# A change to a kernel

A Trainium2 kernel in Tile. Each change is traced through the code before it is run; then its result is given, and at the end why.

## The inputs

From the reference program:

~~~python
D_MODEL = 1024
BATCH = 1
SEQ = 512
DEPTH = 2
HEAD_DIM = 64
A_HEADS = 4
DILATED_PATTERNS = ((128, 1), (512, 4), (2048, 16))
WIN_BLOCK = 64
B_HEADS = 8
MLA_Q_LORA = 384
MLA_KV_LORA = 256
MLA_NOPE = 64
MLA_ROPE = 32
MLA_V = 64
ROPE_THETA = 10000.0
C_HEADS = 4
DIFF_QK = 32
DIFF_V = 64
D_FF = 2816
QUERY_BLOCK = 128
EPS = 1e-6
NEG_INF = -1e30
A_COLS = 3 * A_HEADS * HEAD_DIM
B_COLS = MLA_Q_LORA + MLA_KV_LORA + MLA_ROPE
C_COLS = 2 * (C_HEADS * 2 * DIFF_QK) + C_HEADS * DIFF_V
N_IN = A_COLS + B_COLS + C_COLS
D_MIX = A_HEADS * HEAD_DIM + B_HEADS * MLA_V + C_HEADS * DIFF_V
kernel_name = "hybrid_dilated_mla_diff_macaron_encoder"
_drawn_inputs = setup_inputs
def setup_inputs(seed: int = 0) -> dict:
    key = jax.random.key(seed)
    ks = iter(jax.random.split(key, 32))
    f32 = jnp.float32
    def dense(shape, fan_in):
        return jax.random.normal(next(ks), shape, f32) * (fan_in ** -0.5)
    def gain(shape):
        return 1.0 + 0.02 * jax.random.normal(next(ks), shape, f32)
    return {
        "x": jax.random.normal(next(ks), (BATCH, SEQ, D_MODEL), f32),
        "positions": jnp.broadcast_to(jnp.arange(SEQ, dtype=jnp.int32), (BATCH, SEQ)),
        "ffn1_norm": gain((DEPTH, D_MODEL)),
        "ffn1_w_gate": dense((DEPTH, D_MODEL, D_FF), D_MODEL),
        "ffn1_w_up": dense((DEPTH, D_MODEL, D_FF), D_MODEL),
        "ffn1_w_down": dense((DEPTH, D_FF, D_MODEL), D_FF),
        "mix_norm": gain((DEPTH, D_MODEL)),
        "w_in": dense((DEPTH, D_MODEL, N_IN), D_MODEL),
        "mla_q_norm": gain((DEPTH, MLA_Q_LORA)),
        "mla_w_uq": dense((DEPTH, MLA_Q_LORA, B_HEADS * (MLA_NOPE + MLA_ROPE)), MLA_Q_LORA),
        "mla_kv_norm": gain((DEPTH, MLA_KV_LORA)),
        "mla_w_ukv": dense((DEPTH, MLA_KV_LORA, B_HEADS * (MLA_NOPE + MLA_V)), MLA_KV_LORA),
        "diff_lambda_q1": 0.1 * jax.random.normal(next(ks), (DEPTH, DIFF_QK), f32),
        "diff_lambda_k1": 0.1 * jax.random.normal(next(ks), (DEPTH, DIFF_QK), f32),
        "diff_lambda_q2": 0.1 * jax.random.normal(next(ks), (DEPTH, DIFF_QK), f32),
        "diff_lambda_k2": 0.1 * jax.random.normal(next(ks), (DEPTH, DIFF_QK), f32),
        "diff_head_norm": gain((DEPTH, DIFF_V)),
        "w_out": dense((DEPTH, D_MIX, D_MODEL), D_MIX),
        "ffn2_norm": gain((DEPTH, D_MODEL)),
        "ffn2_w_gate": dense((DEPTH, D_MODEL, D_FF), D_MODEL),
        "ffn2_w_up": dense((DEPTH, D_MODEL, D_FF), D_MODEL),
        "ffn2_w_down": dense((DEPTH, D_FF, D_MODEL), D_FF),
        "final_norm": gain((D_MODEL,)),
    }
def setup_inputs(seed=0):
    import zlib
    import numpy as np
    out = dict(_drawn_inputs(seed))
    spreads = {}
    factors = {'ffn1_norm': 4.17,
     'mix_norm': 2.944,
     'mla_q_norm': 8.0,
     'mla_kv_norm': 8.0,
     'diff_lambda_k2': 4.032,
     'diff_head_norm': 5.375,
     'ffn2_norm': 5.408,
     'final_norm': 2.741}
    for name, (base, spread) in spreads.items():
        noise = np.random.default_rng([zlib.crc32(name.encode()), seed]).standard_normal(out[name].shape)
        drawn = base * np.exp(spread * noise) if base else spread * noise
        out[name] = __import__('jax').numpy.asarray(drawn.astype(out[name].dtype))
    for name, factor in factors.items():
        out[name] = (out[name] * factor).astype(out[name].dtype)
    return out
~~~

## The kernel

This version passes the check below. Parts that the changes do not touch are left out, as marked.

~~~python
import heapq
import math
from contextlib import ExitStack
from functools import partial
import numpy as np
import concourse.bass as bass
import concourse.tile as tile
from concourse import mybir
F32 = mybir.dt.float32
F32R = mybir.dt.float32r
I32 = mybir.dt.int32
AF = mybir.ActivationFunctionType
ALU = mybir.AluOpType
AX = mybir.AxisListType
P = 128
D = 1024
S = 512
DEPTH = 2
DFF = 2816
# ... lines 20 to 26 stand in the diff
CUT = 288
A_SLOPE = [2.0 ** -(2 * i + 1) for i in range(4)]
C_SLOPE = [2.0 ** -(2 * i + 2) for i in range(4)]
BIG = 3.0e38
G_F1, G_MIX, G_F2, G_FIN, G_Q, G_KV, G_DH = 0, 16, 32, 48, 56, 62, 66
NG = 68
C_ID, C_BONES, C_ONES, C_INV, C_SGN, C_CSC, C_ASC = 0, 128, 256, 384, 385, 386, 388
NCONST = 390
class Base:
    def __init__(self, pool, shape, dtype, name, n):
        self.pool, self.shape, self.dtype, self.name, self.n = pool, list(shape), dtype, name, n
        self.log = []
        self.users = 0
        self.tile = self.place = None
class View:
    def __init__(self, base, box, shape, cuts, plain=True):
        self.base, self.box, self.shape, self.cuts, self.plain = base, box, shape, cuts, plain
    def __getitem__(self, idx):
        if not isinstance(idx, tuple):
            idx = (idx,)
        box, shape = list(self.box), []
        dim = 0
        for d, n in enumerate(self.shape):
            i = idx[d] if d < len(idx) else slice(None)
            if isinstance(i, int):
                lo, hi = i, i + 1
            else:
                lo, hi, _ = i.indices(n)
                shape.append(len(range(*i.indices(n))))
            if self.plain:
                a = self.dims[d] if hasattr(self, "dims") else d
                box[a] = (box[a][0] + lo, box[a][0] + hi)
        v = View(self.base, box, shape, self.cuts + [lambda t: t[idx]], self.plain)
        if self.plain:
            dims = self.dims if hasattr(self, "dims") else list(range(len(self.shape)))
            v.dims = [a for d, a in enumerate(dims) if not (d < len(idx) and isinstance(idx[d], int))]
            if any(isinstance(i, slice) and i.step not in (None, 1) for i in idx):
                v.plain = False
        return v
    def _same(self, cut, shape=None, plain=None):
        v = View(self.base, self.box, self.shape if shape is None else shape, self.cuts + [cut],
                 self.plain if plain is None else plain)
# ... lines 69 to 71 left out
    def bitcast(self, dt):
        return self._same(lambda t: t.bitcast(dt))
    def rearrange(self, pattern, shape, **kw):
        return self._same(lambda t: t.rearrange(pattern, **kw), shape, False)
    def broadcast_to(self, shape):
        return self._same(lambda t: t.broadcast_to(shape), shape, False)
    def real(self):
        t = self.base.tile
        for c in self.cuts:
            t = c(t)
        return t
    def free(self):
        n = 1
# ... lines 85 to 90 stand in the diff
def overlap(a, b):
    return all(x[0] < y[1] and y[0] < x[1] for x, y in zip(a, b))
class Engine:
    def __init__(self, rec, name, nc_eng):
        self.rec, self.name, self.nc_eng = rec, name, nc_eng
    def __getattr__(self, what):
        fn = getattr(self.nc_eng, what)
        def record(*args, after=(), **kw):
            return self.rec.add(self.name, what, fn, args, kw, after)
        return record
SETS = {AF.Silu: 1, AF.Exp: 2, AF.Ln: 2, AF.Sin: 3}
HOP = {("PE", "ACT"): 140, ("PE", "DVE"): 140, ("ACT", "DVE"): 70, ("DVE", "ACT"): 70, ("ACT", "PE"): 205, ("DVE", "PE"): 200,
       ("POOL", "PE"): 90, ("ACT", "POOL"): 155, ("DVE", "POOL"): 145, ("POOL", "ACT"): 15, ("POOL", "DVE"): 15}
class Recorder:
    def __init__(self, nc, pools, sizes, window):
        self.nc = nc
        self.pools, self.sizes, self.window = pools, sizes, window
        self.ops = []
        self.n = 0
        self.hold = {}
        self.tensor = Engine(self, "PE", nc.tensor)
        self.vector = Engine(self, "DVE", nc.vector)
        self.scalar = Engine(self, "ACT", nc.scalar)
        self.gpsimd = Engine(self, "POOL", nc.gpsimd)
        self.sync = Engine(self, "DMA", nc.sync)
    def tile(self, pool, shape, dtype, name):
        self.n += 1
        b = Base(pool, shape, dtype, f"{name}_{self.n}", self.n)
        return View(b, [(0, s) for s in shape], list(shape), [])
    def cost(self, eng, what, args, kw, out):
        n = out.free() if isinstance(out, View) else 1
        psum = any(isinstance(a, View) and a.base.pool == "psum" for a in args[1:])
# ... lines 123 to 126 left out
        if eng == "DVE":
            if what in ("tensor_copy", "tensor_scalar") and not psum:
# ... lines 129 to 131 left out
            return 65 + 1.05 * n + (64 if any(isinstance(a, View) and a.free() == 1 for a in args[1:]) else 0), 60
        if eng == "ACT":
            if what == "preload_act_table_set":
                return 1283, 0
            t = (55 if psum else 95) + 0.835 * n
# ... lines 137 to 145 stand in the diff
        o.prio, o.hold = o.idx, self.hold
        views = [a for a in list(args) + list(kw.values()) if isinstance(a, View)]
        out = args[0] if args and isinstance(args[0], View) else None
        o.writes = [v for v in (out, kw.get("accum_out")) if v is not None]
        if eng == "DMA" and out is None:
            out = next(iter(views))
        o.reads = [v for v in views if not any(v is w for w in o.writes)] + list(after)
        o.dur, o.lat = self.cost(eng, what, args, kw, out)
        o.func = 2 if what == "preload_act_table_set" else SETS.get(args[2], 0) if what == "activation" else 0
        deps = set()
        for v in o.reads:
            for i, box, w in v.base.log:
                if w and overlap(box, v.box):
                    deps.add(i)
        for v in o.writes:
            for i, box, w in v.base.log:
                if overlap(box, v.box):
                    deps.add(i)
# ... lines 164 to 166 left out
        for v in o.reads:
            v.base.log.append((o.idx, v.box, False))
        for v in o.writes:
            inside = lambda box: all(y[0] <= x[0] and x[1] <= y[1] for x, y in zip(box, v.box))
            v.base.log = [e for e in v.base.log if not inside(e[1])] if v.plain else v.base.log
            v.base.log.append((o.idx, v.box, True))
        o.deps = deps
        self.ops.append(o)
        return o
    def spans(self):
        first, last = {}, {}
# ... lines 178 to 181 left out
        load = {p: np.zeros(len(self.ops) + 1, np.int32) for p in self.sizes}
# ... lines 183 to 187 left out
    def schedule(self):
# ... lines 189 to 192 left out
        for o in ops:
            waits[o.idx] = len(o.deps)
            for i in o.deps:
                outs[i].append(o.idx)
        load, first, last = self.spans()
# ... lines 198 to 200 left out
        left = {}
# ... lines 202 to 205 left out
        done = [False] * len(ops)
        oldest = 0
        table = 0
        order = []
        for o in ops:
            if not waits[o.idx]:
# ... lines 212 to 214 left out
        while nleft:
            while releases and releases[0][0] <= t:
                _, k, pool, n = heapq.heappop(releases)
# ... lines 218 to 299 left out
        return order
    def issue(self):
        for o in self.schedule():
            for b in o.bases.values():
                if b.tile is None:
                    kw = {} if b.place is None else {"tag": f"{b.pool}{b.place}"}
                    b.tile = self.pools[b.pool].tile(b.shape, b.dtype, name=b.name, **kw)
            real = lambda a: a.real() if isinstance(a, View) else a
            o.fn(*[real(a) for a in o.args], **{k: real(a) for k, a in o.kw.items()})
def slowly(steps, n):
    for _ in steps:
        for _ in range(n):
            yield
def finish(steps):
    while True:
# ... lines 315 to 318 left out
class Kern:
    def __init__(self, ctx, tc, io, out):
        self.nc = tc
        self.io = io
        self.out = out
        self.n = 0
        self.nd, self.ba = [], [[] for _ in range(4)]
        self.running = []
    def name(self, s):
        self.n += 1
        return f"{s}_{self.n}"
    def slot(self, s, dt=F32, parts=P):
# ... lines 331 to 341 stand in the diff
        return self.nc.tile("psum", [P, S], F32, s)
    def col(self, s, n=1):
        return self.nc.tile("small", [P, n], F32, s)
    def start(self, steps):
        self.running.append(steps)
    def tick(self):
        for g in list(self.running):
            if next(g, 1):
                self.running.remove(g)
    def ticking(self, steps):
        for _ in steps:
            self.tick()
    def settle(self):
        while self.running:
# ... lines 356 to 367 stand in the diff
    def load_piece(self, n):
# ... lines 369 to 380 stand in the diff
            nc.gpsimd.dma_start(t[:, 1], b[0], accum_op=ALU.add)
        elif kind == "b":
            nc.sync.dma_start(t[:, 1], b[3])
        else:
            nc.sync.dma_start(t[:, 0], b[2])
            nc.gpsimd.dma_start(t[:, 0], b[3], accum_op=ALU.add)
            nc.sync.dma_start(t[:, 1], b[1])
        return t
    def split_piece(self, n):
        nc = self.nc
# ... lines 391 to 419 stand in the diff
        mm = partial(self.nc.tensor.matmul, **kw)
        mm(ps, a[0], b[0], start=first, stop=False)
        mm(ps, a[0], b[1], start=False, stop=False)
        mm(ps, a[1], b[0], start=False, stop=last)
    class Norm:
        pass
    def norm_chunk(self, nm, src, gain, last):
        nc = self.nc
        lo = None
        if gain is not None and nm.fold:
            self.start(self.norm_fold(nm, src, gain, nm.n))
            nm.n += 1
        elif gain is not None:
            lo = self.norm_split(nm, src, gain)
        sq = self.slot("sq")
        nc.scalar.activation(sq, src, AF.Square)
# ... lines 436 to 438 left out
        if nm.acc is None:
            nm.acc = sq
        else:
            nc.gpsimd.tensor_tensor(nm.acc, nm.acc, sq, ALU.add)
# ... lines 443 to 447 left out
    def norm_split(self, nm, src, gain):
        nc = self.nc
        hi, lo = self.pair("xg")
        nc.scalar.activation(hi, src, AF.Copy, scale=gain)
        nm.xg.append((hi, lo))
        return lambda: nc.vector.scalar_tensor_tensor(lo, src, gain, hi.bitcast(F32), ALU.mult, ALU.subtract)
    def norm_fold(self, nm, src, gain, m):
        nc = self.nc
        left, right = slice(0, HS), slice(HS, S)
        g = self.slot("xg")
        nm.xg[m] = g
        nc.scalar.activation(g, src, AF.Copy, scale=gain)
# ... lines 460 to 481 left out
        t, fac, g1 = nm.t[m], nm.fac[m], nm.xg[m]
# ... lines 483 to 493 left out
        nc.scalar.copy(h, t34)
        if not nm.plain:
            nc.vector.tensor_tensor(vl, g, vh.bitcast(F32), ALU.subtract)
        yield
        nc.vector.tensor_tensor(l2, t[:, right], h2.bitcast(F32), ALU.subtract)
        nc.vector.tensor_tensor(l, t34, h.bitcast(F32), ALU.subtract)
        fac["21"], fac["22"] = (vh[:, left], vl[:, left]), (vh[:, right], vl[:, right])
        fac["T3"], fac["T4"] = (h[:, left], l[:, left]), (h[:, right], l[:, right])
    def new_norm(self, dim=D, table=False, fold=False):
        nm = Kern.Norm()
        nm.fold, nm.fac, nm.t, nm.plain, nm.n = fold, {}, {}, None, 0
        nm.xg, nm.acc, nm.r, nm.rc, nm.dim, nm.table = {} if fold else [], None, None, None, dim, table
        return nm
    def rstd_steps(self, acc, ones, dim, parts=P):
        nc = self.nc
        hi, lo = self.pair("ss")
        nc.scalar.copy(hi, acc)
        yield
        nc.vector.scalar_tensor_tensor(lo, acc, EPS * dim / parts, hi.bitcast(F32), ALU.add, ALU.subtract)
        yield
        ps = self.ps("ssq")
        nc.tensor.matmul(ps, ones, hi, start=True, stop=False)
        nc.tensor.matmul(ps, ones, lo, start=False, stop=True)
        yield
        y = self.slot("y")
        nc.scalar.activation(y, ps, AF.Ln, scale=1.0 / dim)
        nc.scalar.activation(y, y, AF.Exp, scale=-0.5)
        yield
        t = self.slot("nt")
        nc.vector.scalar_tensor_tensor(t, y, -0.5, y, ALU.mult, ALU.mult)
        nc.vector.scalar_tensor_tensor(t, ps, 1.0 / dim, t, ALU.mult, ALU.mult)
        r = self.slot("r")
# ... lines 526 to 532 stand in the diff
            yield
            (eng or nc.vector).tensor_tensor(lo, src, hi.bitcast(F32), ALU.subtract)
        else:
            nc.scalar.activation(hi, src, AF.Copy, scale=scale)
            yield
            nc.vector.scalar_tensor_tensor(lo, src, scale, hi.bitcast(F32), ALU.mult, ALU.subtract)
        return hi, lo
    def rcol_steps(self, nm):
        nc = self.nc
        while nm.r is None:
# ... lines 543 to 545 left out
        ps = self.ps("rc")
# ... lines 547 to 551 left out
        nm.rc = c
    def setup(self, blocks):
        nc, io = self.nc, self.io
        warm = self.slot("warm")
        nc.vector.memset(warm, 0.0)
        ps = self.ps("warm")
        for n in (S, S, P):
            nc.tensor.matmul(ps[:, 0:n], warm[:, 0:P], warm[:, 0:n], start=True, stop=True)
        self.gains = nc.tile("keep", [P, NG], F32, "gains")
# ... lines 561 to 573 stand in the diff
            nc.sync.dma_start(x[k], io["xT"][:, k, :])
            if k == 0:
                nc.sync.dma_start(self.gains, io["gains"])
            g = self.gains_cols(G_F1, k)
            xh, xl = self.pair("xg")
            nc.scalar.activation(xh, x[k], AF.Copy, scale=g)
# ... lines 580 to 588 stand in the diff
        self.cst = cst
        rep = nc.tile("keep", [P, 256], F32R, "rep")
        nc.vector.tensor_copy(rep, cst[:, C_BONES:C_BONES + 256])
        self.bones = rep[:, 0:P]
        self.ones = rep[:, P:2 * P]
        for k in range(KD):
            self.start(self.norm_chunk(nm, x[k], None, k == KD - 1))
        def fold():
# ... lines 597 to 599 left out
        self.start(fold())
        return nm
    def setup_angles(self):
        nc, io = self.nc, self.io
        cst = self.cst
        self.posr = nc.tile("keep", [P, S], I32, "posr")
        nc.sync.dma_start(self.posr, io["pos"].partition_broadcast(P))
        self.posc = nc.tile("keep", [P, QC], I32, "posc")
        nc.sync.dma_start(self.posc, io["posc"])
        ang = self.slot("ang")
        nc.vector.tensor_copy(ang, self.posr)
        nc.vector.tensor_scalar(ang, ang, cst[:, C_INV:C_INV + 1], None, ALU.mult)
        kk = self.slot("kk")
        magic = 1.5 * 2.0 ** 23
        nc.vector.tensor_scalar(kk, ang, 1.0 / (2 * math.pi), magic, ALU.mult, ALU.add)
        nc.vector.tensor_scalar(kk, kk, magic, None, ALU.subtract)
        c1 = 6.28125
        c2 = float(np.float32(np.floor((2 * math.pi - c1) * 2.0 ** 21) / 2.0 ** 21))
        c3 = 2 * math.pi - c1 - c2
        for c in (c1, c2, c3):
            nc.vector.scalar_tensor_tensor(ang, kk, -c, ang, ALU.mult, ALU.add)
        lim = 3.1415925
        nc.vector.tensor_scalar(ang, ang, lim, -lim, ALU.min, ALU.max)
        self.sinT = nc.tile("keep", [P, S], F32, "sinT")
        self.cosT = nc.tile("keep", [P, S], F32, "cosT")
# ... lines 625 to 628 left out
        nc.vector.tensor_scalar(self.cosT, kk, -2.0, 1.0, ALU.mult, ALU.add)
    def setup_bias(self, q):
        nc = self.nc
        d, f, nd = self.slot("di", I32), self.slot("df"), self.slot("nd")
        nc.gpsimd.tensor_tensor(d, self.posr, self.posc[:, q:q + 1].broadcast_to([P, S]), ALU.subtract)
# ... lines 634 to 637 left out
        t = nc.tile("dram", [P, S], F32, f"nd{q}")
        nc.sync.dma_start(t, nd)
        self.nd.append(t)
        for h in range(4):
            b = self.slot("bi")
            nc.sync.dma_start(b, self.io["lncm"][h, :, q, :])
            yield
            nc.gpsimd.tensor_tensor(b, b, nd, ALU.add)
            t = nc.tile("dram", [P, S], F32, f"ba{h}_{q}")
            nc.sync.dma_start(t, b)
            self.ba[h].append(t)
    def setup_all(self):
        self.setup_angles()
        for q in range(QC):
            yield
# ... lines 653 to 701 stand in the diff
        self.product(pss[0], w[0], nm.plain, range(KD - 1), 0, KD - 1)
        w.append(self.weight())
# ... lines 704 to 729 stand in the diff
        nc.vector.tensor_tensor(lo, t, hi.bitcast(F32), ALU.subtract)
    def down_steps(self, nm, m, ps, x, after):
        nc = self.nc
        t = self.slot("dt")
        nc.vector.scalar_tensor_tensor(t, ps, 0.5, nm.r, ALU.mult, ALU.mult)
        nc.vector.tensor_tensor(x, x, t, ALU.add)
        if after is None:
            nc.sync.dma_start(self.xd[m], x)
            return
        self.x[m] = x
        yield
# ... lines 741 to 754 stand in the diff
            x = {}
            def load_x(m):
                if m < KD:
                    x[m] = self.slot("x")
                    nc.sync.dma_start(x[m], xs[m])
            load_x(0)
            load_x(1)
            for m in range(KD):
                load_x(m + 2)
                if final and half == 1 and m == KD - 1:
                    self.x[m] = x[m]
# ... lines 766 to 774 stand in the diff
        c = slice(qc * P, (qc + 1) * P)
        for i, (q, k) in enumerate(terms):
            self.nc.tensor.matmul(ps, q[:, c], k, start=i == 0, stop=i == len(terms) - 1)
        return ps
    def stack(self, s, parts):
        t = self.slot(s, F32R)
        n = 0
        for src in parts:
            m = src.shape[0]
            self.nc.sync.dma_start(t[n:n + m].bitcast(F32), src.bitcast(F32))
            n += m
        return t[0:n]
    def biased_max(self, ps, bias, scale):
        p, nm = self.slot("p"), self.col("nm")
        self.nc.vector.tensor_tensor_reduce(p, ps, bias, -scale, BIG, ALU.add, ALU.min, accum_out=nm)
        return p, p, nm, -1.0
    def plain_max(self, ps):
        nm = self.col("nm")
        self.nc.vector.tensor_reduce(nm, ps, AX.X, ALU.max, negate=True)
        return None, ps, nm, 1.0
    def exp(self, e):
        p, src, nm, scale = e
        if p is None:
            p = self.slot("p")
        s = self.col("s")
        self.nc.scalar.activation(p, src, AF.Exp, bias=nm, scale=scale, accum_out=s)
        return p, s
    def new_pt(self):
        return (self.bigt("pth", [P, QC, S], F32R), self.bigt("ptl", [P, QC, S], F32R))
    def turn(self, u, pt):
        nc = self.nc
        ps = self.ps("tr")
# ... lines 807 to 811 left out
    def turned_hi(self, u):
        hi, lo, src = u["t"]
        self.nc.scalar.copy(hi, src)
    def turned_lo(self, u):
        hi, lo, src = u["t"]
# ... lines 817 to 819 left out
        ps = self.ps("av")
# ... lines 821 to 829 left out
    def put_v(self, v, kc, ps, rc):
        nc = self.nc
        src = ps.rearrange("p (a e c) -> p a e c", [P, 2, 2, 64], e=2, c=64)
        dst = v[:, :, kc, :].rearrange("p a (f c) -> p a f c", [P, 2, 4, 64], f=4)
        hi = dst[:, :, 0:4:3, :]
        lo = dst[:, :, 1:3, :]
        nc.scalar.activation(hi, src, AF.Copy, scale=rc)
# ... lines 837 to 840 left out
    def mix_blocks(self, l):
        io = self.io
# ... lines 843 to 851 left out
    def project(self, nm, act, cols=P):
        w = self.weight()
        ps = self.ps("pj")
# ... lines 855 to 875 left out
        hi, lo = self.pair(s)
# ... lines 877 to 900 left out
    def mix(self, l, nm, after):
        nc, io = self.nc, self.io
# ... lines 903 to 905 left out
        def stack_c(t, side):
            def act(x):
                hl = yield from self.split_steps(x, "cs", self.cst[:, C_CSC + t:C_CSC + t + 1] if side == "q" else None)
# ... lines 909 to 915 left out
        def stack_a(t, side):
            def act(x):
                hl = yield from self.split_steps(x, "as", self.cst[:, C_ASC + t:C_ASC + t + 1] if side == "q" else None)
# ... lines 919 to 964 left out
        def fill():
# ... lines 966 to 1019 left out
        def head_a(h):
            def load(u):
# ... lines 1022 to 1027 left out
        def head_c(h):
            pr, odd = divmod(h, 2)
            def load(u):
# ... lines 1031 to 1062 left out
        def prep_pair(pr):
# ... lines 1064 to 1070 left out
            qe = self.slot("qe")
# ... lines 1072 to 1078 left out
            ke = self.slot("ke")
            nc.vector.tensor_tensor(ke, ps, nkv.r, ALU.mult)
            sq, sk = self.split_steps(qe, "qe", eng=nc.gpsimd), self.split_steps(ke, "ke", eng=nc.gpsimd)
# ... lines 1082 to 1084 left out
            qe, ke = finish(sq), finish(sk)
# ... lines 1086 to 1102 left out
        def post(u):
            kind, pr = u["pair"]
# ... lines 1105 to 1121 left out
            into = None
            if kind == "b":
                if pr % 2 == 0:
                    bt["mx"] = self.bigt("mx", [P, 2, 2, S], F32R)
                into = bt["mx"][:, pr % 2, 0], bt["mx"][:, pr % 2, 1]
            mixed[k] = yield from self.split_steps(o, "mx", eng=None if kind == "c" else nc.gpsimd, into=into)
        pairs = [("c", 0), ("c", 1), ("a", 0), ("a", 1)] + [("b", i) for i in range(4)]
        units = []
        for kind, pr in pairs:
# ... lines 1131 to 1137 left out
        at = lambda j: units[j] if 0 <= j < n else None
# ... lines 1139 to 1175 left out
        order = T["order"]
# ... lines 1177 to 1191 left out
            ps = self.ps("po")
# ... lines 1193 to 1199 left out
    def run(self):
        nc, g = self.nc, self.gains_cols
        blocks = []
        self.slow = set()
# ... lines 1204 to 1208 left out
        nm = self.setup(blocks)
# ... lines 1210 to 1218 left out
        for l in range(DEPTH):
# ... lines 1220 to 1225 left out
            if l + 1 < DEPTH:
# ... lines 1227 to 1230 left out
    def finale(self, nm):
        nc = self.nc
        last = KD - 1
        gain = [self.gains_cols(G_FIN, k) for k in range(KD)]
        sums = []
        halves = [slice(0, CUT), slice(CUT, S)]
        def after(m):
            sq = self.slot("sq")
# ... lines 1239 to 1241 left out
            if m:
                (nc.gpsimd if m < last - 2 else nc.vector).tensor_tensor(sums[0], sums[0], sq, ALU.add)
            else:
                sums.append(sq)
            if m == last - 2:
                nc.scalar.preload_act_table_set("natural_log_exp_and_others", after=[sq])
            if m == last - 1:
                yield
                hi, lo = self.pair("ss")
                nc.scalar.copy(hi, sums[0])
                nc.vector.scalar_tensor_tensor(lo, sums[0], EPS * D / P, hi.bitcast(F32), ALU.add, ALU.subtract)
                yield
                sums[:] = [self.ps("ssq") for _ in halves]
                for ps, hv in zip(sums, halves):
# ... lines 1256 to 1270 stand in the diff
                nc.vector.scalar_tensor_tensor(t[:, hv], ps[:, hv], 0.5, nm.r[:, hv], ALU.mult, ALU.mult)
                nc.vector.tensor_tensor(x[:, hv], x[:, hv], t[:, hv], ALU.add)
                nc.scalar.activation(sq[:, hv], x[:, hv], AF.Square)
                nc.tensor.matmul(ssq[:, hv], self.cst[:, C_ONES:C_ONES + P], sq[:, hv], start=False, stop=True)
                nc.scalar.activation(y[:, hv], ssq[:, hv], AF.Ln, scale=1.0 / D)
                nc.scalar.activation(y[:, hv], y[:, hv], AF.Exp, scale=-0.5)
                nc.vector.scalar_tensor_tensor(nt[:, hv], y[:, hv], -0.5, y[:, hv], ALU.mult, ALU.mult)
                nc.vector.scalar_tensor_tensor(nt[:, hv], ssq[:, hv], 1.0 / D, nt[:, hv], ALU.mult, ALU.mult)
                nc.vector.scalar_tensor_tensor(r[:, hv], nt[:, hv], 1.5, y[:, hv], ALU.add, ALU.mult)
            outs = [self.bigt("out", [P, 4, S]) for _ in range(2)]
            for hv in halves:
                for k in range(KD):
                    o, x = outs[k // 4][:, k % 4, hv], self.x[k][:, hv]
                    if k < last:
                        (nc.gpsimd if k in (0, 2) else nc.vector).tensor_tensor(o, x, r[:, hv], ALU.mult)
                    else:
                        nc.vector.scalar_tensor_tensor(o, x, gain[k], r[:, hv], ALU.mult, ALU.mult)
                    if k % 2:
                        nc.sync.dma_start(self.out[:, k - 1:k + 1, hv], outs[k // 4][:, k % 4 - 1:k % 4 + 1, hv])
# ... lines 1290 to 1297 stand in the diff
        pool = lambda name, bufs, **kw: ctx.enter_context(tc.tile_pool(name=name, bufs=bufs, **kw))
        pools = {"keep": pool("keep", 1)}
        for name in SIZES:
            pools[name] = pool(name, 1, **({"space": bass.MemoryType.PSUM} if name == "psum" else {}))
        pools["dram"] = pool("dram", 1, space=bass.MemoryType.DRAM)
        rec = Recorder(tc.nc, pools, SIZES, WINDOW)
        Kern(None, rec, io, out).run()
        rec.issue()
def host_layout(inp):
    f = {k: np.asarray(v) for k, v in inp.items()}
    ca = np.ascontiguousarray
    a = {}
    a["xT"] = ca(f["x"][0].T.reshape(KD, P, S).transpose(1, 0, 2))
    pos = f["positions"].astype(np.int32, copy=False)
    a["pos"] = ca(pos.reshape(1, S))
    a["posc"] = ca(pos.reshape(QC, P).T)
    def gu(w):
# ... lines 1315 to 1321 stand in the diff
    a["wf"] = ca(np.stack([w[..., c:c + P] for c in feats], axis=1))
    a["wva"] = ca(np.concatenate([w[..., 512:768], w[..., 1408:1440]], axis=-1))
    a["wvc"] = ca(w[..., 1952:2208])
    uq = f["mla_w_uq"].reshape(DEPTH, 3, P, 8, 96)
    nope = uq[..., :64].reshape(DEPTH, 3, P, 4, P)
    rope = uq[..., 64:].reshape(DEPTH, 3, P, 2, P)
    a["wuq"] = ca(np.concatenate([nope, rope], axis=3).transpose(0, 2, 3, 1, 4))
    ukv = f["mla_w_ukv"].reshape(DEPTH, 2, P, 8, 128)
    a["wkvn"] = ca(ukv[..., :64].reshape(DEPTH, 2, P, 4, P).transpose(0, 2, 3, 1, 4))
    a["wkvv"] = ca(ukv[..., 64:].reshape(DEPTH, 2, P, 512).transpose(0, 2, 1, 3))
    a["wo"] = ca(f["w_out"].reshape(DEPTH, KD, P, KD, P).transpose(0, 3, 2, 1, 4))
    def cols(v):
        return v.reshape(-1, P).T
    dh = f["diff_head_norm"]
    a["gains"] = ca(np.concatenate([
        cols(f["ffn1_norm"]), cols(f["mix_norm"]), cols(f["ffn2_norm"]), cols(f["final_norm"]),
        cols(f["mla_q_norm"]), cols(f["mla_kv_norm"]), np.concatenate([dh, dh], axis=1).T], axis=1))
    a["lams"] = ca(np.concatenate([f["diff_lambda_q1"], f["diff_lambda_k1"],
                                   f["diff_lambda_q2"], f["diff_lambda_k2"]], axis=1))
    c = np.zeros((P, NCONST), np.float32)
    p = np.arange(P)
    c[:, C_ID:C_ID + P] = np.eye(P)
    c[:, C_BONES:C_BONES + P] = (p[:, None] // 64) == (p[None, :] // 64)
    c[:, C_ONES:C_ONES + P] = 1.0
    inv = np.float32(10000.0) ** (-np.arange(16, dtype=np.float32) / np.float32(16))
    c[:, C_INV] = inv[p % 16]
    c[:, C_SGN] = np.where(p % 32 < 16, -1.0, 1.0)
# ... lines 1349 to 1352 left out
    d = np.abs(np.arange(S)[:, None] - np.arange(S)[None, :])
# ... lines 1354 to 1358 left out
def kernel(**inputs):
# ... lines 1360 to 1362 left out
    arrays, io = {}, {}
    for name, a in host_layout(inputs).items():
        arrays[f"in_{name}_dram"] = a
        io[name] = nc.dram_tensor(f"in_{name}_dram", a.shape, mybir.dt.from_np(a.dtype), kind="ExternalInput").ap()
# ... lines 1367 to 1372 left out
~~~

## The check

Each version is built for the chip and then run in the instruction-level simulator with its race detector on. The run must end, and the outputs must be finite and agree with the reference within bounds. A version can fail by a data race, a semaphore race, a deadlock, NaN or inf, wrong values, a read of memory that it has not written, or a refusal by the build. The simulator fills memory that was never written with NaN and refuses most reads of bytes that still belong to an earlier tile. Tile gives a tile its slot at its first write; tiles of one tag take their slots in the order in which the code first writes them, while other ready work may be reordered; a deadlock over slots is found when the kernel is built. The race detector takes semaphore waits and drains, with what follows from them, as order. Queue order serves between TensorE's matmuls and transposes, except in the row-tile case below; on another engine it does not order a compute instruction's write after an earlier compute instruction's read, whatever the distance. It also counts as data races, when nothing orders them, two engines on one PSUM bank and 32-partition quadrant, reads included; two matmuls from different row tiles of one tiling mode into one bank and quadrant; and two Pool instructions in which different Q7 cores both read or both write the same 16 partitions, the cores being counted from each operand's start partition. A wait on an engine's compute instruction covers its earlier compute instructions. Most reads of SBUF or PSUM bytes last written under another tensor's name are refused, padding included.

## Change 1, to the kernel above

~~~diff
--- before.py
+++ after.py
@@ -20,7 +20,7 @@
 KD = D // P
 QC = S // P
 NJ = DFF // P
-HJ = NJ // 2
+NH = (12, 10)
 HD = KD // 2
 HS = S // 2
 EPS = 1e-6
@@ -85,6 +85,11 @@
         for s in self.shape[1:]:
             n *= s
         return n
+class Rows:
+    def __init__(self, n, tiles):
+        self.n, self.tiles = n, tiles
+    def __getitem__(self, idx):
+        return self.tiles[idx[1] // self.n][(idx[0], idx[1] % self.n) + tuple(idx[2:])]
 class Op:
     __slots__ = ("idx", "eng", "fn", "args", "kw", "dur", "lat", "reads", "writes", "deps", "waits", "outs",
                  "start", "end", "func", "prio", "bases", "hold", "who")
@@ -137,9 +142,9 @@
             return t + (180 if "accum_out" in kw else 93 if isinstance(kw.get("scale"), View) else 0), 60
         if eng == "POOL":
             if what == "dma_start":
-                return 1000, 3000
+                return 900, 4200
             return (120 + 1.08 * n if what == "tensor_scalar" else 145 + 2.11 * n), 60
-        return max(650, out.shape[0] * 4 * n / 360), 2000
+        return max(650, out.shape[0] * 4 * n / 360), 2600
     def add(self, eng, what, fn, args, kw, after):
         o = Op()
         o.idx, o.eng, o.fn, o.args, o.kw = len(self.ops), eng, fn, args, kw
@@ -331,11 +336,13 @@
         return self.nc.tile("slots", [parts, S], dt, s)
     def pair(self, s):
         return self.slot(s + "h", F32R), self.slot(s + "l", F32R)
-    def duo(self, s, shape=(P, 2, S), dt=F32R):
-        return self.nc.tile("duo", list(shape), dt, s)
-    def dpair(self, s):
-        t = self.duo(s)
-        return t[:, 0], t[:, 1]
+    def rows(self, s, shape, dt=F32R):
+        n = 1
+        for d in shape[2:]:
+            n *= d
+        n = min(S // n, shape[1])
+        return Rows(n, [self.nc.tile("slots", [P, min(n, shape[1] - i)] + list(shape[2:]), dt, s)
+                        for i in range(0, shape[1], n)])
     def bigt(self, s, shape, dt=F32):
         return self.nc.tile("big", shape, dt, s)
     def ps(self, s):
@@ -356,12 +363,16 @@
             self.tick()
     def stream(self, blocks):
         self.pieces = []
+        self.loads = []
         for n, b in enumerate(blocks):
+            at = len(self.pieces)
             if isinstance(b, tuple):
-                b = [b[1][:, i // 2, HD * (i % 2):HD * (i % 2) + HD] for i in range(4)]
-                self.pieces += [(kind, b) for kind in "abcd"]
+                bs = [[w[:, i // 2, HD * (i % 2):HD * (i % 2) + HD] for i in range(4)] for w in b]
+                self.pieces += [(kind, b) for kind in "abcd" for b in bs]
+                self.loads += [at + i for i in (0, 1, 4, 5, 2, 3, 6, 7)]
             else:
                 self.pieces.append(("slow" if n in self.slow else "", b))
+                self.loads.append(at)
         self.raw = {}
         self.halves = {}
         self.nload = self.nsplit = self.nget = 0
@@ -369,12 +380,13 @@
         nc = self.nc
         kind, b = self.pieces[n]
         if kind in ("", "slow"):
-            t = self.duo("wr", b.shape, F32)
-            nc.sync.dma_start(t, b)
+            t = self.rows("wr", b.shape, F32)
+            for i, a in enumerate(t.tiles):
+                nc.sync.dma_start(a, b[:, t.n * i:t.n * i + a.shape[1]])
             return t
         if kind == "d":
             return None
-        t = self.duo("wr", (P, 2, HD, P), F32)
+        t = self.rows("wr", (P, 2, HD, P), F32)
         if kind == "a":
             nc.sync.dma_start(t[:, 0], b[0])
             nc.sync.dma_start(t[:, 1], b[2])
@@ -391,29 +403,36 @@
         kind = self.pieces[n][0]
         t = self.raw[n]
         if kind == "b":
-            nc.vector.tensor_tensor(t[:, 0], self.raw[n + 1][:, 0], self.raw[n - 1][:, 0], ALU.add)
+            nc.vector.tensor_tensor(t[:, 0], self.raw[n + 2][:, 0], self.raw[n - 2][:, 0], ALU.add)
         elif kind == "d":
-            t = self.duo("wr", (P, 1, HD, P), F32)
-            nc.vector.tensor_tensor(t[:, 0], self.raw[n - 2][:, 0], self.raw[n - 1][:, 1], ALU.add)
-        hi, lo = self.duo("wh", t.shape), self.duo("wl", t.shape)
-        nc.scalar.copy(hi, t)
-        (nc.gpsimd if kind == "slow" else nc.vector).tensor_tensor(lo, t, hi.bitcast(F32), ALU.subtract)
+            t = self.rows("wr", (P, 1, HD, P), F32)
+            nc.vector.tensor_tensor(t[:, 0], self.raw[n - 4][:, 0], self.raw[n - 2][:, 1], ALU.add)
+        hi, lo = (Rows(t.n, [self.nc.tile("slots", a.shape, F32R, s) for a in t.tiles]) for s in ("wh", "wl"))
+        for a, h, l in zip(t.tiles, hi.tiles, lo.tiles):
+            nc.scalar.copy(h, a)
+            (nc.gpsimd if kind == "slow" else nc.vector).tensor_tensor(l, a, h.bitcast(F32), ALU.subtract)
         self.halves[n] = (hi, lo)
     def advance(self, ahead=1):
-        while self.nload < len(self.pieces) and self.nload < self.nget + T["load"]:
-            self.raw[self.nload] = self.load_piece(self.nload)
+        while self.nload < len(self.pieces):
+            n = self.loads[self.nload]
+            if self.nload >= self.nget + T["load" if self.pieces[n][0] in tuple("abcd") else "plainload"]:
+                break
+            if n not in self.raw:
+                self.raw[n] = self.load_piece(n)
             self.nload += 1
-        fold = self.pieces[min(self.nget, len(self.pieces) - 1)][0] in "abcd" and self.pieces[self.nget][0]
-        while self.nsplit < self.nload and self.nsplit < self.nget + 1 + (T["split"] if fold else ahead):
-            if self.pieces[self.nsplit][0] == "b" and self.nload < self.nsplit + 2:
-                break
-            if self.nsplit not in self.halves:
-                self.split_piece(self.nsplit)
+        fold = self.pieces[self.nget][0] in tuple("abcd")
+        while self.nsplit < len(self.pieces) and self.nsplit < self.nget + 1 + (T["split"] if fold else ahead):
+            n = self.nsplit
+            if n not in self.halves:
+                kind = self.pieces[n][0]
+                if any(m not in self.raw for m in ((n, n + 2) if kind == "b" else (n,))):
+                    break
+                self.split_piece(n)
             self.nsplit += 1
     def weight(self, ahead=1):
         self.advance(ahead)
         w = self.halves.pop(self.nget)
-        self.raw.pop(self.nget - 3, None)
+        self.raw.pop(self.nget - 6, None)
         self.nget += 1
         return w
     def mm3(self, ps, a, b, first, last, **kw):
@@ -526,7 +545,7 @@
         nc.vector.scalar_tensor_tensor(r, t, 1.5, y, ALU.add, ALU.mult)
         return r
     def split_steps(self, src, s, scale=None, eng=None, into=None):
-        hi, lo = into or (self.pair(s) if s in ("qe", "ke") else self.dpair(s))
+        hi, lo = into or (self.pair(s))
         nc = self.nc
         if scale is None:
             nc.scalar.copy(hi, src)
@@ -561,13 +580,13 @@
         nm = self.new_norm(table=True, fold=True)
         self.stream(blocks)
         src = self.pieces[0][1]
-        t = self.duo("wr", src.shape, F32)
-        hi, lo = self.duo("wh", t.shape), self.duo("wl", t.shape)
-        def part(c):
-            nc.sync.dma_start(t[:, c], src[:, c])
-            nc.scalar.copy(hi[:, c], t[:, c])
-            nc.vector.tensor_tensor(lo[:, c], t[:, c], hi[:, c].bitcast(F32), ALU.subtract)
-        part(slice(0, 2))
+        t, hi, lo = self.rows("wr", src.shape, F32), self.rows("wh", src.shape), self.rows("wl", src.shape)
+        def part(i, c):
+            a, h, l = (v.tiles[i][:, c] for v in (t, hi, lo))
+            nc.sync.dma_start(a, src[:, HD * i + c.start:HD * i + c.stop])
+            nc.scalar.copy(h, a)
+            nc.vector.tensor_tensor(l, a, h.bitcast(F32), ALU.subtract)
+        part(0, slice(0, 2))
         x = [self.slot("x") for _ in range(KD)]
         nm.plain = []
         for k in range(KD):
@@ -580,9 +599,9 @@
             nc.vector.scalar_tensor_tensor(xl, x[k], g, xh.bitcast(F32), ALU.mult, ALU.subtract)
             nm.plain.append((xh, xl))
             if k == 0:
-                part(slice(2, KD))
+                part(0, slice(2, HD))
+                part(1, slice(0, HD))
         self.raw[0], self.halves[0] = t, (hi, lo)
-        self.nload = self.nsplit = 1
         cst = nc.tile("keep", [P, NCONST], F32, "cst")
         nc.sync.dma_start(cst, io["consts"])
         self.ident = cst[:, C_ID:C_ID + P]
@@ -653,49 +672,73 @@
             yield from self.setup_bias(q)
     def ffn_blocks(self, l, f):
         out = []
-        for h in range(2):
-            for j in range(HJ):
-                w = self.io["wgu"][l, f, h * HJ + j]
-                out += [w[:, 0], w[:, 1]] if (l, f, h) == (0, 0, 0) and j < T["plain"] else [("gu", w)]
+        for h, n in enumerate(NH):
+            at = sum(NH[:h])
+            for j in range(at, at + n, 2):
+                w = [self.io["wgu"][l, f, j + i] for i in range(2)]
+                out += [v[:, i] for v in w for i in range(2)] if (l, f, j) == (0, 0, 0) else [tuple(w)]
             for m in range(KD):
-                out.append(self.io["wdn"][l, f, h, m, :, 0:6])
-                out.append(self.io["wdn"][l, f, h, m, :, 6:11])
+                out += [self.io["wdn"][l, f, m, :, k:min(k + 4, at + n)] for k in range(at, at + n, 4)]
         return out
     def product(self, ps, w, rhs, ks, first, last, i0=0):
         for k in ks:
             self.mm3(ps, (w[0][:, k - i0, :], w[1][:, k - i0, :]), rhs[k], k == first, k == last)
             if k % 2:
                 self.tick()
-    def folded(self, ps, w, i, nm, fac, first):
-        for k in range(HD):
-            while fac not in nm.fac.get(k, ()):
-                self.tick()
-            self.mm3(ps[:, 0:HS], (w[0][:, i, k, :], w[1][:, i, k, :]), nm.fac[k][fac],
-                     first and k == 0, k == HD - 1, skip_group_check=not first)
-        self.tick()
+    def folded(self, ps, ws, i, nm, fac, new):
+        for n, w in enumerate(ws):
+            for k in range(HD):
+                while fac not in nm.fac.get(k, ()):
+                    self.tick()
+                self.mm3(ps[:, HS * n:HS * n + HS], (w[0][:, i, k, :], w[1][:, i, k, :]), nm.fac[k][fac],
+                         new and n == k == 0, k == HD - 1, skip_group_check=not (new and n == 0))
+            self.tick()
     def gate_up(self, nm, hi, lo):
         nc = self.nc
-        left, right = slice(0, HS), slice(HS, S)
         r1, r7, r2 = (self.ps("gu") for _ in range(3))
-        s1, s2, u, t = (self.slot(n) for n in ("s1", "s2", "u", "t1"))
-        w = self.weight()
+        s1, s7, s2, ul, ur, tl = (self.slot(n) for n in ("s1", "s7", "s2", "u", "u", "t1"))
+        two = lambda: [self.weight(), self.weight()]
+        w = two()
         self.folded(r1, w, 0, nm, "11", True)
-        nc.scalar.copy(s1[:, left], r1[:, left])
+        nc.scalar.copy(s1, r1)
         self.folded(r7, w, 1, nm, "T3", True)
-        nc.scalar.copy(s1[:, right], r7[:, left])
-        w = self.weight()
+        nc.scalar.copy(s7, r7)
+        w = two()
         self.folded(r1, w, 0, nm, "T2", False)
-        nc.scalar.copy(s2[:, left], r1[:, left])
+        nc.scalar.copy(s2, r1)
         self.folded(r7, w, 1, nm, "T4", False)
-        nc.vector.tensor_tensor(u[:, left], r7[:, left], s2[:, left], ALU.add)
-        w = self.weight()
+        nc.vector.tensor_tensor(ul, r7, s2, ALU.add)
+        w = two()
         self.folded(r1, w, 0, nm, "T1", False)
-        nc.vector.tensor_tensor(u[:, right], r1[:, left], s1[:, right], ALU.add)
+        nc.vector.tensor_tensor(ur, r1, s7, ALU.add)
         self.folded(r2, w, 1, nm, "21", True)
-        nc.vector.tensor_tensor(t[:, left], r2[:, left], s1[:, left], ALU.add)
-        w = self.weight()
+        nc.vector.tensor_tensor(tl, r2, s1, ALU.add)
+        w = two()
         self.folded(r1, w, 0, nm, "22", False)
-        self.start(self.gate_steps(nm, r1, t, u, hi, lo))
+        self.start(self.gate_steps(nm, (tl, r1), (ul, ur), hi, lo))
+    def gate_steps(self, nm, t, u, hi, lo):
+        nc = self.nc
+        by_tile = lambda a: a.rearrange("p (j s) -> p j s", [P, 2, HS], j=2)
+        while nm.r is None:
+            yield
+        tl, r1 = t
+        tr = self.slot("t1")
+        r = by_tile(nm.r)
+        for h, (a, b) in reversed(list(enumerate(((tl, tl), (tr, r1))))):
+            nc.vector.tensor_tensor(by_tile(a), by_tile(b), r[:, h:h + 1].broadcast_to([P, 2, HS]), ALU.mult)
+        yield
+        nc.scalar.activation(tl, tl, AF.Silu)
+        nc.scalar.activation(tr, tr, AF.Silu)
+        yield
+        for h, a in enumerate((tl, tr)):
+            nc.vector.scalar_tensor_tensor(a, u[h], -1.0, a, ALU.mult, ALU.mult)
+        yield
+        half = [slice(0, HS), slice(HS, S)]
+        for h, a in enumerate((tl, tr)):
+            nc.scalar.copy(hi[:, :, half[h]], by_tile(a))
+        yield
+        for h, a in enumerate((tl, tr)):
+            nc.vector.tensor_tensor(lo[:, :, half[h]], by_tile(a), hi[:, :, half[h]].bitcast(F32), ALU.subtract)
     def gate_up_plain(self, nm, hi, lo):
         w = [self.weight()]
         pss = [self.ps("gu"), self.ps("gu")]
@@ -704,26 +747,17 @@
         self.product(pss[1], w[1], nm.plain, range(KD - 1), 0, KD - 1)
         for g in range(2):
             self.product(pss[g], w[g], nm.plain, [KD - 1], 0, KD - 1)
-        self.start(self.gate_steps(nm, pss[0], None, pss[1], hi, lo))
-    def gate_steps(self, nm, r1, t, u, hi, lo):
-        nc = self.nc
-        left, right = slice(0, HS), slice(HS, S)
+        self.start(self.gate_steps_plain(nm, pss, hi, lo))
+    def gate_steps_plain(self, nm, pss, hi, lo):
+        nc = self.nc
         while nm.r is None:
             yield
-        plain = t is None
-        if plain:
-            t = self.slot("t1")
-            nc.vector.tensor_tensor(t, r1, nm.r, ALU.mult)
-        else:
-            nc.vector.tensor_tensor(t[:, right], r1[:, left], nm.r[:, right], ALU.mult)
-            nc.vector.tensor_tensor(t[:, left], t[:, left], nm.r[:, left], ALU.mult)
+        t = self.slot("t1")
+        nc.vector.tensor_tensor(t, pss[0], nm.r, ALU.mult)
         yield
         nc.scalar.activation(t, t, AF.Silu)
         yield
-        if plain:
-            nc.vector.tensor_tensor(t, u, t, ALU.mult)
-        else:
-            nc.vector.scalar_tensor_tensor(t, u, -1.0, t, ALU.mult, ALU.mult)
+        nc.vector.tensor_tensor(t, pss[1], t, ALU.mult)
         yield
         nc.scalar.copy(hi, t)
         yield
@@ -741,14 +775,18 @@
         yield from after(m)
     def ffn(self, nm, xs, after, task=None, final=None):
         nc = self.nc
-        for half in range(2):
+        for half, nh in enumerate(NH):
             hh = [self.bigt("hh", [P, 4, S], F32R) for _ in range(3)]
             hl = [self.bigt("hl", [P, 4, S], F32R) for _ in range(3)]
-            h = [(hh[k // 4][:, k % 4, :], hl[k // 4][:, k % 4, :]) for k in range(HJ)]
-            for j in range(HJ):
+            h = [(hh[k // 4][:, k % 4, :], hl[k // 4][:, k % 4, :]) for k in range(nh)]
+            for j in range(0, nh, 2):
                 if j == 4 and task and half == 0:
                     self.start(slowly(task, 6))
-                (self.gate_up_plain if nm.plain and half == 0 and j < T["plain"] else self.gate_up)(nm, *h[j])
+                if nm.plain and half == j == 0:
+                    self.gate_up_plain(nm, *h[0])
+                    self.gate_up_plain(nm, *h[1])
+                else:
+                    self.gate_up(nm, hh[j // 4][:, j % 4:j % 4 + 2, :], hl[j // 4][:, j % 4:j % 4 + 2, :])
             if half == 1:
                 nm.xg = nm.fac = nm.t = nm.plain = None
                 xs = [self.xd[m] for m in range(KD)]
@@ -766,9 +804,9 @@
                     final(h)
                     return
                 ps = self.ps("dn")
-                for c in range(2):
+                for c in range(0, nh, 4):
                     w = self.weight()
-                    self.product(ps, w, h, range(6 * c, 6 + 5 * c), 0, HJ - 1, 6 * c)
+                    self.product(ps, w, h, range(c, min(c + 4, nh)), 0, nh - 1, c)
                 self.start(self.down_steps(nm, m, ps, x[m], after if half == 1 else None))
     def scores(self, terms, qc):
         ps = self.ps("sc")
@@ -1256,15 +1294,15 @@
                     nc.tensor.matmul(ps[:, hv], self.ones, hi[:, hv], start=True, stop=False)
                     nc.tensor.matmul(ps[:, hv], self.ones, lo[:, hv], start=False, stop=False)
         def final(h):
-            ws = [self.weight() for _ in range(2)]
+            ws = [self.weight() for _ in range(0, len(h), 4)]
             x = self.x[last]
             t, sq, y, nt, r = (self.slot(s) for s in ("dt", "sq", "y", "nt", "r"))
             for i, hv in enumerate(halves):
                 ps = self.ps("dn")
-                for k in range(HJ):
-                    w = ws[k // 6]
-                    self.mm3(ps[:, hv], (w[0][:, k % 6, :], w[1][:, k % 6, :]), [a[:, hv] for a in h[k]],
-                             k == 0, k == HJ - 1)
+                for k in range(len(h)):
+                    w = ws[k // 4]
+                    self.mm3(ps[:, hv], (w[0][:, k % 4, :], w[1][:, k % 4, :]), [a[:, hv] for a in h[k]],
+                             k == 0, k == len(h) - 1)
                     self.tick()
                 self.settle()
                 ssq = sums[i]
@@ -1290,8 +1328,8 @@
         self.ffn(nm, self.xd, after, final=final)
     def gains_cols(self, base, k):
         return self.gains[:, base + k:base + k + 1]
-T = {'plain': 2, 'load': 6, 'split': 2, 'offs': (1, 3, 5, 6), 'fill': (3, 3, 3, 2, 2, 2, 1), 'v': 18, 'pairs': (22, 32, 40), 'tl': 1, 'po': 2, 'grp': 2, 'yst': 2, 'pool': (4, 5, 11, 17, 19, 21, 23, 25), 'cstt': 3, 'psc': 0, 'order': (0, 6, 1, 3, 7, 4, 2, 5)}
-SIZES = {'slots': 49, 'duo': 13, 'big': 6, 'psum': 8, 'small': 24}
+T = {'load': 14, 'split': 5, 'plainload': 6, 'offs': (1, 3, 5, 6), 'fill': (3, 3, 3, 2, 2, 2, 1), 'v': 18, 'pairs': (22, 32, 40), 'tl': 1, 'po': 2, 'grp': 2, 'yst': 2, 'pool': (4, 5, 11, 17, 19, 21, 23, 25), 'cstt': 3, 'psc': 0, 'order': (0, 6, 1, 3, 7, 4, 2, 5)}
+SIZES = {'slots': 75, 'big': 6, 'psum': 8, 'small': 24}
 WINDOW = {'PE': 600, 'ACT': 250, 'DVE': 400, 'POOL': 1200, 'DMA': 250}
 def emit(tc, io, out):
     with ExitStack() as ctx, tc.manual_schedule():
@@ -1315,7 +1353,7 @@
         return w.reshape(DEPTH, KD, P, NJ, P).transpose(0, 3, 2, 1, 4)
     a["wgu"] = ca(np.stack([np.stack([gu(f[n + "_w_gate"]), gu(f[n + "_w_up"])], axis=3)
                             for n in ("ffn1", "ffn2")], axis=1))
-    a["wdn"] = ca(np.stack([f[n + "_w_down"].reshape(DEPTH, 2, HJ, P, KD, P).transpose(0, 1, 4, 3, 2, 5)
+    a["wdn"] = ca(np.stack([f[n + "_w_down"].reshape(DEPTH, NJ, P, KD, P).transpose(0, 3, 2, 1, 4)
                             for n in ("ffn1", "ffn2")], axis=1))
     w = f["w_in"].reshape(DEPTH, KD, P, -1).transpose(0, 2, 1, 3)
     feats = [0, 128, 256, 384] + [768 + P * i for i in range(5)] + [1440 + P * i for i in range(4)]
~~~

### Trace

1. Hunks in order.
 - `NH = (12, 10)` replaces HJ: FFN tiles per half.
 - `Rows`: list of 2 KiB tiles indexed by the second index.
 - Cost constants for DMA: schedule only.
 - `duo`/`dpair` replaced by `rows` in pool "slots".
 - `stream`: eight pieces per pair of j, and a `loads` order.
 - `load_piece`, `split_piece`, `advance`, `weight`: tiles wr/wh/wl, indices n±2, n-4, pop of nget-6.
 - `split_steps`: `pair` unless `into` is given.
 - `setup`: first weight in two tiles; initial counters no longer set to 1.
 - `ffn_blocks`, `folded`, `gate_up`, `gate_steps`, `gate_steps_plain`, `ffn`, `final`: whole-bank r1, r7, r2, slots s1, s7, s2, u, t1, big hh/hl.
 - T, SIZES, and host layout of wdn.

2. Space. Before: 49 slots of 2 KiB plus 13 duo of 4 KiB ([P,2,S] fp32) = 98 + 52 = 150 KiB. After: 75 × 2 = 150 KiB. `big` keeps 6 × 8 KiB. Does any `rows` tile exceed 2 KiB? n = S // (elements per row), so n rows are at most 512 words; a 288-column row gives n = 1, 1152 bytes. The total is exactly unchanged.

3. `Rows` indexing. For (P,2,HD,P), n = min(512 // 512, 2) = 1, giving two tiles [P,1,4,128]. `t[:, 1]` takes tiles[1][(:, 0)], shape [P,4,128], matching b[2]. `w[0][:, i, k, :]` gives tiles[i][:, 0, k, :] = [P,128]. For (P,8,128), n = 4: k = 0 → tile 0 row 0; k = 5 → tile 1 row 1; k = 7 → tile 1 row 3. For the wdn tail (P,2,128), n = 2, indices 0 and 1 → tile 0. Uses in the unprinted mix code need an integer second index; those lines are left out.

4. Load order. A pair at piece `at` is a0 a1 b0 b1 c0 c1 d0 d1, loaded as at+0,1,4,5,2,3,6,7. Can a split look for a raw piece not loaded? b0 is n = at+2: `raw[n + 2]` is c0 and `raw[n - 2]` is a0, same j. d0 at at+6: `raw[n - 4]` is b0, `raw[n - 2]` is c0. The b split breaks until both n and n+2 are in raw. A piece's load position exceeds its index by at most 2, and the load window is at least nget+6, so the piece needed by `weight` is always loaded before `halves.pop`.

5. Is a raw popped too early? At weight nget, raw[nget-6] goes. Any unsplit d has n ≥ nget+1 by then, so n-4 ≥ nget-3. For d1 = at+7 with nget = at+7, raw[at+3] is still there, since only up to at+1 has been popped. Key d maps to None, but the test is `n not in self.raw`, so it counts as loaded; the split then makes its own tile. Closed.

6. First trips. `self.raw[0], self.halves[0]` are set while nload = nsplit = 0. `advance` finds 0 in raw and in halves and skips both, counting on. Pieces 0 to 3 are gate0, up0, gate1, up1; two `gate_up_plain` calls take two each. `part(0, 0:2)`, `part(0, 2:4)`, `part(1, 0:4)` load src rows 0–1, 2–3, 4–7: all eight rows are written before reads. The last piece has nget < len, so `self.pieces[self.nget]` is in range.

7. Who writes tile 0 of a b piece? The load fills only `t[:, 1]`; the split's DVE add writes `t[:, 0]` in full before `nc.scalar.copy(h, a)`. For c, `t[:, 0]` is a plain DMA then an accumulating one. Does anything order the two? Both writes go through `add`, and the second has the first's overlapping box in its deps; Tile makes the semaphores. The Trainium skill says that accumulation must wait for the earlier DMA, and it does through that write dependence.

8. PSUM in `folded`. r1 is [P,512], one bank. n = 0, k = 0: start=True clears the bank's bits and writes columns 0–255. n = 1, k = 0: `new and n == k == 0` is False, so start=False over columns 256–511. Does it add stale values? The Trainium skill's PSUM page states that the first matmul clears the whole bank's bits for its quadrants, so columns 256–511 have clear bits and are overwritten. Group checking is skipped for n = 1. Next "T2" with new False adds on both halves, after the ACT copy `s1 <- r1`, which precedes it as a read dependency. r7 takes T3 then T4 the same way; r1 then takes T1 and 22, r2 takes 21.

9. Values. Old: s1 left = r1 after 11, s1 right = r7 after T3; now s1, s7. ul = r7 + s2, ur = r1 + s7, tl = r2 + s1, right gate = r1 after 22. Each matches the old formula, with columns now (j, s) for one sequence half. Each DVE op has one PSUM input at most.

10. `gate_steps`. `by_tile(nm.r)` is [P,2 halves,256]; `r[:, h:h+1]` broadcast gives the half's factor to both j. Reversed order: tr = r1·r right first, then tl in place. Silu, then u·(-1)·t, as before. `hi[:, :, half[h]]` is [P,2,256], and h = 0, 1 cover all of both j rows. A suspicion that a down product reads only a partly written row: its read box [row, 0:512] overlaps both writes in the log, so it depends on both. Closed.

11. Counts in `ffn`. Half 0: j = 0,2,…,10; j = 10 → hh[2] rows 2:4. Half 1: j = 0…8; j = 8 → hh[2] rows 0:2; rows 2, 3 are neither written nor read. Down weights: range(0,12,4) three pieces, range(0,10,4) three with 4, 4, 2. Blocks k = 12, 16, 20 with ends 16, 20, 22. `final` takes three, k = 9 → ws[2] row 1. stop at k = nh-1. All six big tiles are as before.

12. Host: reshape (DEPTH,22,P,8,P), transpose(0,3,2,1,4) → (l, m, p, j, c); the stack inserts f. `io["wdn"][l, f, m, :, k:...]` is [P,≤4,P], contraction on partitions. Right.

13. Slot deadlock? Loading 14 ahead holds roughly 24 slots of raw, with up to six split pieces at four slots each, beside norm factors and x. The placing rule of `schedule` is left out; the recorder computes live spans against SIZES, and no printed line exceeds 75 for certain. PSUM tiles per unit remain three; the two plain units take four together, as before.

14. Weighing: indices, values and accumulation close. The riskiest new access is the start=False write into columns 256–511, closed by the bank-wide clear of the first matmul. The residual risk is slot pressure in the unprinted scheduler. A pass is forecast.

Verdict before the run: it passes the check (chance of passing: 80 in 100).

### Result

The version read memory that it had not written, or went out of bounds.

~~~text
RuntimeError: Attempt to read data for sbuf tensor hl_541_4044 (id: 800) accessed memory that's potentially conflicting with
  - hh_46_1688 (line 311, 
~~~

## Trying a fix

The message says that a read of `hl_541_4044` met bytes still last written as `hh_46_1688`, a `big` tile likely of half 0. `gate_steps` records its work over five ticks, and `lo` comes only in the fifth. `product` ticks after odd k. With `NH = (12, 10)`, half 1's last pair is k = 8 and 9, and the first down product reaches k = 8 after the ticks of k = 1, 3, 5, 7: four. `hi` is recorded, `lo` is not. For a read, the recorder finds dependencies only on logged writes, so this read of `hl[2]` gets none. Before, k = 10 followed five ticks; half 0 still has five at k = 10. The repair can record `lo` by the fourth tick. Dropping the yield before it covers every layer; `settle` would also drain unrelated steps. `final` ticks after every k, so it is safe.

~~~diff
--- before.py
+++ after.py
@@ -737,5 +737,4 @@
         for h, a in enumerate((tl, tr)):
             nc.scalar.copy(hi[:, :, half[h]], by_tile(a))
-        yield
         for h, a in enumerate((tl, tr)):
             nc.vector.tensor_tensor(lo[:, :, half[h]], by_tile(a), hi[:, :, half[h]].bitcast(F32), ALU.subtract)
~~~

The fourth tick now records both `hi` copies and both `lo` subtractions, before the matmuls of k = 8 and 9 are added, so their reads depend on all the writes. Half 0 has a tick to spare. No tile is added and the space total stays. The schedule shifts a little, so slot pressure or a fault that the early stop hid could show. The arithmetic of the rest closes, so a pass is the likelier outcome. Chance of passing: 85 in 100.

The patched version passed the check.

The pass confirms that recording `lo` one tick earlier cures the read; the patched version was not run on a chip. The logged dependences still decide which operations must be issued first, and Tile makes its waits from the issued order; only the separate step for `lo` is given up. The protection remains a count: half 1 has exactly the four ticks it needs before k = 8, with none spare, so a smaller last half would need more ticks before that read, or the producer's work recorded in fewer steps.

## Why change 1 failed

The recorder sets dependences in recording order: `add` searches a log of earlier operations, and `gate_steps` adds to that log only when `tick` advances it. In the kernel before the change, HJ = 11 gave exactly the five ticks needed before k = 10.

A chip would be harmed too: by the code, nothing makes the write precede the read, so the matmul can take old bytes (not run).

The trace in hindsight. Step 10 went wrong: "its read box [row, 0:512] overlaps both writes in the log, so it depends on both". It assumed that the writes were already logged, but `self.start` records nothing.

Counting the `yield` lines of `gate_steps` against `if k % 2` and its `self.tick()` would have shown the shortage. Step 11 found that half 1 ends at j = 8 but did not connect that with ticks.

Step 5 has a harmless slip: before the `weight` call at nget = at+7, the last raw popped is `raw[at]`, not `raw[at+1]`. Its conclusion stands. Step 13's slot pressure was not what failed, and the patched version passed with SIZES unchanged.

To carry over. When a change alters tile counts in a kernel whose generators record operations on ticks, count the ticks given before the first recorded read against the advances the producer needs, for each half; for a read, a dependence log sees only writes recorded earlier.
